# A change to a kernel

A Trainium2 kernel in raw Bass. Each change is traced through the code before it is run; then its result is given, and at the end why.

## The inputs

From the reference program:

~~~python
D_MODEL = 1024
BATCH = 1
SEQ = 1024
DEPTH = 1
DEC_BATCH = 8
DEC_SEQ = 16
PAST_LEN = 256
CHUNK = 64
QBLOCK = 128
HEAD_DIM = 64
N_HEADS = D_MODEL // HEAD_DIM
GROUP_HEADS = N_HEADS // 4
SB_HEADS = GROUP_HEADS
SWA_HEADS = GROUP_HEADS
SWA_KV_HEADS = max(1, SWA_HEADS // 2)
SWA_GROUP = SWA_HEADS // SWA_KV_HEADS
WINDOW = 128
DIFF_HEADS = GROUP_HEADS
DIFF_QK_DIM = HEAD_DIM // 2
FOX_HEADS = GROUP_HEADS
D_FF = 4 * D_MODEL
PLE_DIM = 256
NUM_BUCKETS = 32
MAX_DISTANCE = 128
T5_HEADS = SWA_HEADS + DIFF_HEADS
RMS_EPS = 1e-6
NEG_INF = -1e30
IN_WIDTHS = ((SB_HEADS * HEAD_DIM,) * 3
             + (SWA_HEADS * HEAD_DIM, SWA_KV_HEADS * HEAD_DIM, SWA_KV_HEADS * HEAD_DIM)
             + (DIFF_HEADS * HEAD_DIM,) * 3
             + (FOX_HEADS * HEAD_DIM,) * 3
             + (FOX_HEADS,))
D_IN = sum(IN_WIDTHS)
kernel_name = "hybrid_streaming_encoder_step"
_drawn_inputs = setup_inputs
def setup_inputs(seed: int = 0) -> dict:
    key = jax.random.key(seed)
    ks = jax.random.split(key, 26)
    nrm = lambda k, shape, sc: jax.random.normal(k, shape, jnp.float32) * sc
    wk = min(WINDOW, PAST_LEN)
    return {
        "x_prompt": nrm(ks[0], (BATCH, SEQ, D_MODEL), 1.0),
        "x_sample": nrm(ks[1], (DEC_BATCH, DEC_SEQ, D_MODEL), 1.0),
        "cache_a_kv": nrm(ks[2], (DEPTH, DEC_BATCH, PAST_LEN, 2, SB_HEADS, HEAD_DIM), 1.0),
        "cache_b_kv": nrm(ks[3], (DEPTH, DEC_BATCH, wk, 2, SWA_KV_HEADS, HEAD_DIM), 1.0),
        "cache_c_kv": nrm(ks[4], (DEPTH, DEC_BATCH, PAST_LEN, 2, DIFF_HEADS, HEAD_DIM), 1.0),
        "cache_d_kv": nrm(ks[5], (DEPTH, DEC_BATCH, PAST_LEN, 2, FOX_HEADS, HEAD_DIM), 1.0),
        "cache_d_logf": jax.nn.log_sigmoid(2.0 + nrm(ks[6], (DEPTH, DEC_BATCH, PAST_LEN, FOX_HEADS), 0.5)),
        "p_prompt": nrm(ks[7], (DEPTH, BATCH, SEQ, PLE_DIM), 1.0),
        "p_sample": nrm(ks[8], (DEPTH, DEC_BATCH, DEC_SEQ, PLE_DIM), 1.0),
        "g_attn": 1.0 + nrm(ks[9], (DEPTH, D_MODEL), 0.05),
        "w_in": nrm(ks[10], (DEPTH, D_MODEL, D_IN), D_MODEL ** -0.5),
        "b_f": 2.0 + nrm(ks[11], (DEPTH, FOX_HEADS), 0.1),
        "swa_sinks": nrm(ks[12], (DEPTH, SWA_HEADS), 0.5),
        "lam_q": nrm(ks[13], (DEPTH, 2, DIFF_QK_DIM), 0.1),
        "lam_k": nrm(ks[14], (DEPTH, 2, DIFF_QK_DIM), 0.1),
        "diff_gain": 1.0 + nrm(ks[15], (DEPTH, HEAD_DIM), 0.05),
        "rel_bias": nrm(ks[16], (NUM_BUCKETS, T5_HEADS), 0.1),
        "w_out": nrm(ks[17], (DEPTH, D_MODEL, D_MODEL), D_MODEL ** -0.5),
        "g_mlp": 1.0 + nrm(ks[18], (DEPTH, D_MODEL), 0.05),
        "w_up": nrm(ks[19], (DEPTH, D_MODEL, D_FF), D_MODEL ** -0.5),
        "w_down": nrm(ks[20], (DEPTH, D_FF, D_MODEL), D_FF ** -0.5),
        "w_ple_gate": nrm(ks[21], (DEPTH, D_MODEL, D_MODEL), D_MODEL ** -0.5),
        "w_ple_proj": nrm(ks[22], (DEPTH, PLE_DIM, D_MODEL), PLE_DIM ** -0.5),
        "g_final": 1.0 + nrm(ks[23], (D_MODEL,), 0.05),
    }
def setup_inputs(seed=0):
    import zlib
    import numpy as np
    out = dict(_drawn_inputs(seed))
    spreads = {}
    factors = {'cache_d_logf': 6.569, 'swa_sinks': 8.0, 'lam_q': 3.683, 'lam_k': 6.49, 'diff_gain': 3.221}
    for name, (base, spread) in spreads.items():
        noise = np.random.default_rng([zlib.crc32(name.encode()), seed]).standard_normal(out[name].shape)
        drawn = base * np.exp(spread * noise) if base else spread * noise
        out[name] = __import__('jax').numpy.asarray(drawn.astype(out[name].dtype))
    for name, factor in factors.items():
        out[name] = (out[name] * factor).astype(out[name].dtype)
    return out
~~~

## The kernel

This version passes the check below. Parts that the changes do not touch are left out, as marked.

~~~python
from contextlib import ExitStack
import concourse.bass as bass
from concourse import mybir
F32 = mybir.dt.float32
F32R = mybir.dt.float32r
ALU = mybir.AluOpType
ACT = mybir.ActivationFunctionType
AX = mybir.AxisListType
P = 128
D = 1024
SEQ = 1024
DEC_B, DEC_S, PAST = 8, 16, 256
# ... lines 13 to 15 left out
HD = 64
# ... lines 17 to 27 left out
BAND = 384
# ... lines 29 to 32 left out
Q_COL = {"A": 0, "B": 768, "C": 1280, "D": 2048}
K_COL = {"A": 256, "B": 1024, "C": 1536, "D": 2304}
V_COL = {"A": 512, "B": 1152, "C": 1792, "D": 2560}
GROUPS = "ABCD"
DF_COL = 2816
def encoder(nc, i, o):
    with ExitStack() as ctx:
        def sem(name):
            return ctx.enter_context(nc.semaphore(name))
        proj = nc.dram_tensor("proj_rows", (TILES * P, D_IN), F32).ap()
        heads = nc.dram_tensor("head_rows", (TILES * P, D), F32).ap()
        toep = nc.dram_tensor("bias_rows", (8, P * BAND), F32).ap()
# ... lines 45 to 56 left out
        def w_load(sp, s, r, src, first=False):
            if not first:
                sp.wait_ge(w_lo, s - RAW + 1)
            sp.dma_start(wraw[:, r, 0:src.shape[-1]], src).then_inc(w_in[r], 16)
# ... lines 61 to 74 left out
        with ExitStack() as mem:
            def sb(name, shape, dt=F32):
                return mem.enter_context(nc.sbuf_tensor(name, shape, dt))
# ... lines 78 to 109 left out
        def turn(n, src, TP, half):
            if n:
                nc.tensor.wait_ge(x_lo, 2 * (n - 1) + half + 1)
            for k in range(4):
                last = nc.tensor.transpose(TP[half][:, k * P:(k + 1) * P], src[:, (4 * half + k) * P:(4 * half + k + 1) * P], ident)
# ... lines 115 to 125 left out
        with ExitStack() as mem:
            def sb(name, shape, dt=F32):
                return mem.enter_context(nc.sbuf_tensor(name, shape, dt))
# ... lines 129 to 268 left out
        with ExitStack() as mem:
            def sb(name, shape, dt=F32):
                return mem.enter_context(nc.sbuf_tensor(name, shape, dt))
# ... lines 272 to 288 left out
            with nc.Block() as block:
# ... lines 290 to 306 left out
                def _(act):
# ... lines 308 to 310 left out
                    nc.scalar.activation(ga[:, :, :], ga[:, :, :], ACT.Exp, scale=-1.0).then_inc(z_a, 1)
                    act.wait_ge(z_a, 2)
                    nc.scalar.activation(ga[:, :, :], ga[:, :, :], ACT.Ln, bias=1.0).then_inc(z_a, 1)
                @block.vector
                def _(dve):
# ... lines 316 to 327 left out
                    for n, (src, dst) in enumerate(((fp, fps), (fs, fss))):
                        dve.wait_ge(z_v, 5)
                        nc.vector.tensor_tensor_scan(dst[:, :], src[:, :], src[:, :], 0.0, ALU.add, ALU.min).then_inc(z_v, 1)
# ... lines 331 to 352 left out
        with ExitStack() as mem:
            def sb(name, shape, dt=F32):
                return mem.enter_context(nc.sbuf_tensor(name, shape, dt))
            W = 1024
# ... lines 357 to 371 left out
            pr = [sb(f"probs{x}", [P, W]) for x in range(4)]
            cs = [sb(f"log_weights{x}", [P, W]) for x in range(2)]
# ... lines 374 to 378 left out
            st_ = sb("stats", [P, 64])
# ... lines 380 to 382 left out
            S = [mem.enter_context(nc.psum_tensor(f"scores{x}", [P, W], F32)) for x in range(2)]
            TB = [mem.enter_context(nc.psum_tensor(f"turns{x}", [P, 512], F32)) for x in range(3)]
            OP = mem.enter_context(nc.psum_tensor("outs", [P, 512], F32))
# ... lines 386 to 388 left out
            NAMES = {
                "rows_in": "loads of a head's queries and keys", "job_in0": "other loads of the even head", "job_in1": "loads of the odd head",
# ... lines 391 to 393 left out
                "a_abs": "A: |z|", "a_exp": "A: exp(-|z|)", "a_ln": "A: ln(1 + exp(-|z|))",
                "a_sp": "A: softplus(z)", "a_sum": "A: summed from the newest key back",
                "a_logw": "A: log weights, the scores have been read", "a_ready": "A: weights can be transposed",
                "b_max": "B: negated row maximum without the sink", "m_ready": "B, C, D: a unit's negated row maximum",
                "e_ready": "B, C, D: a unit's exponentials, its scores have been read",
                "b_sink": "B: the sink's exponential",
                "c_recip": "C: 1 / the second map's row sum", "c_lam": "C: the second map's factor",
                "f_gates": "D: the sample's gates, queries less keys", "f_ready": "D: with their mask", "f_scores": "D: scores with gates",
                "twice": "VectorE: rows of keys or queries stand twice",
                "prep_hi": "ScalarE: the high part of turned keys or queries",
                "c_ready": "C: weights can be transposed",
                "bd_ready": "GpSimd: the sample's weights for new keys, spread", "ot_full": "PE: the sample's output, turned",
                "ot_read": "it is in SBUF", "o_full": "PE: a tile's output is in PSUM", "o_read": "it is in SBUF",
                "o_sum": "B: row sum with the sink", "o_recip": "B, C, D: 1 / row sum",
                "n_sq": "C: squared outputs", "n_sum": "C: their sums", "n_mean": "C: mean squares", "n_ln": "C: their logs",
                "n_rstd": "C: 1 / rms", "n_scaled": "C: outputs scaled by it", "n_done": "C: the head's output is normed",
                "bias_near": "B, C: a head's near bias with its mask", "bias_ready": "B, C: a head's bias tiles",
# ... lines 411 to 415 left out
            def group(i):
                return JOBS[i // TILES][0]
# ... lines 418 to 423 left out
            def gated(i):
                return group(i) == "D" and not is_sample(i)
            def keys(i):
                n = P * (i % TILES + 1)
                if is_sample(i):
                    return P * cached(group(i)) + DEC_S
                return min(n, 2 * P) if group(i) == "B" else n
            def blocks(i):
                return cached(group(i)) + 1 if is_sample(i) else keys(i) // P
            def first_block(i):
                return i % TILES - keys(i) // P + 1
            UNITS = [(i, m) for i in range(NT) for m in range(2 if group(i) == "C" else 1)]
            UNIT = {u: n for n, u in enumerate(UNITS)}
            def tiles_before(i, groups):
                return sum(group(x) in groups for x in range(i))
            def units_before(u, groups):
                return sum(group(x) in groups for x, _ in UNITS[:u])
            def prep_chunks(job):
                c = cached(JOBS[job][0])
                return [("prep", job, "k", 0), ("prep", job, "k", 4), ("prep", job, "q", 0), ("prep", job, "q", 4), ("prep", job, "m", 0)] + \
                    [("prep", job, "c", x) for x in range(0, DEC_B * c, 4)]
            ORDER, AFTER = prep_chunks(0), {}
            for i_ in range(NT):
                ORDER += [("tile", i_, b) for b in range(0, blocks(i_), 4)]
                AFTER[i_] = []
                nxt, t_ = i_ // TILES + 1, i_ % TILES
                if nxt < len(JOBS) and t_ <= 4:
                    AFTER[i_] = prep_chunks(nxt)[2 * t_:2 * (t_ + 1)]
                ORDER += AFTER[i_]
            WHERE = {c: n for n, c in enumerate(ORDER)}
            PREP = {c: k for k, c in enumerate(c for c in ORDER if c[0] == "prep")}
            PREP_LIST, PREPS = list(PREP), len(PREP)
            def loads(g):
                return {"A": 2, "B": 12, "C": 12, "D": 4 + DEC_B}[g]
            per = {"rows_in": 16 * 3 * len(JOBS), "job_in0": 16 * sum(map(loads, GROUPS)), "turned": len(ORDER), "s_full": len(UNITS),
                   "b_max": 2 * TILES, "m_ready": len(UNITS) - 2 * TILES, "e_ready": len(UNITS) - 2 * TILES,
                   "bd_ready": len(JOBS), "ot_full": len(JOBS), "ot_read": len(JOBS), "o_full": NT, "o_read": NT,
                   "o_sum": 2 * TILES, "b_sink": 2 * TILES, "o_recip": 6 * TILES, "prep_hi": PREPS, "twice": PREPS,
                   "f_gates": 2, "f_ready": 2, "f_scores": 2 * SAMPLE, "bias_near": 4, "bias_ready": 4,
                   "stored0": 16 * 4, "stored1": 16 * 4}
            per["job_in1"] = per["job_in0"]
            per.update({f"read{x}": len(range(x, len(ORDER), 3)) for x in range(3)})
            per.update({n: 2 * TILES for n in NAMES if n[:2] in ("a_", "c_")})
            per.update({n: 2 for n in NAMES if n[:2] == "n_"})
            assert set(per) == set(NAMES)
            turn_of = {"j": 0}
            def at(name, k):
                return (NT if name == "o_full" else 1) + per[name] * turn_of["j"] + k
            def heads_loop(eng, body):
                with eng.Fori(0, 2) as j:
                    turn_of["j"] = j
                    body(j)
                turn_of["j"] = 2
            def wait_read(eng, n):
                eng.wait_ge(q[f"read{n % 3}"], at(f"read{n % 3}", n // 3 + 1))
            def wait_tile_turned(eng, i):
                last = WHERE[("tile", i, 4 * ((blocks(i) - 1) // 4))] + 1 if i >= 0 else 0
                eng.wait_ge(q["turned"], at("turned", last))
            def wait_weights(eng, i):
                g = group(i)
                if g in "AC":
                    name = "a_ready" if g == "A" else "c_ready"
                    eng.wait_ge(q[name], at(name, tiles_before(i, g) + 1))
                else:
# ... lines 488 to 495 stand in the diff
            def evacuate_tile(eng, copy, i):
                for b in range(0, blocks(i), 4):
                    n = WHERE[("tile", i, b)]
                    k = min(4, blocks(i) - b) * P
                    eng.wait_ge(q["turned"], at("turned", n + 1))
                    eng.wait_ge(q["o_full"], at("o_full", max(i - 1, 0)))
                    copy(pt[i % 2][:, b * P:b * P + k], TB[n % 3][:, 0:k]).then_inc(q[f"read{n % 3}"], 1)
            def scale(g):
                return 32 ** -0.5 if g == "C" else HD ** -0.5
            def low_rows(g):
                return (slice(32, 64), slice(96, 128)) if g == "C" else (slice(HD, 2 * HD),)
            def by_sequence(ap):
                return ap.rearrange("p (b n) -> p b n", b=DEC_B)
            def spread(e):
                return qz[:, e, :].rearrange("p (b c) -> p b c", b=DEC_B)[:, :, 0:DEC_S]
            def new_keys(ks_part, job):
                c = cached(JOBS[job][0])
                return ks_part[:, JOBS[job][1], :, P * c:P * c + DEC_S]
            def past_keys(ks_part, job, x):
                c = cached(JOBS[job][0])
                return ks_part[:, JOBS[job][1], x // c:x // c + 4 // c, 0:P * c]
            with nc.Block() as block:
                @block.sync
                def _(sp):
                    sp.dma_start(msk[:, :], i["consts"]).then_inc(a_in, 16)
                    sp.dma_start(lq[:, :], i["lam_q"].partition_broadcast(P)).then_inc(a_in, 16)
                    sp.dma_start(lk[:, :], i["lam_k"].partition_broadcast(P)).then_inc(a_in, 16)
                    sp.dma_start(dg[:, :], i["diff_gain"].partition_broadcast(P)).then_inc(a_in, 16)
                    sp.wait_ge(primed_sem, 1)
                    def body(j):
                        for job, (g, e) in enumerate(JOBS):
                            h = 2 * j + e
                            kvh = j if g == "B" else h
                            cache = i[f"cache_{g.lower()}_kv"]
                            nb = DEC_B * cached(g)
                            vcol = 128 if g == "B" else 256
                            done = q[f"job_in{e}"]
                            def rows_of(col, hh):
                                return proj[:, bass.ds(col + HD * hh, HD)].rearrange("(t p) d -> p t d", p=P)
                            def cache_of(col):
                                return cache[:, bass.ds(col + HD * kvh, HD)].rearrange("(s p) d -> p s d", p=P)
                            sp.wait_ge(q["twice"], at("twice", PREP[prep_chunks(job - 1)[-1]] + 1 if job else 0))
                            sp.dma_start(kr[:, :, :], rows_of(K_COL[g], kvh)).then_inc(q["rows_in"], 16)
                            sp.dma_start(qr[:, :, :], rows_of(Q_COL[g], h)).then_inc(q["rows_in"], 16)
                            sp.dma_start(kc[:, 0:nb, :], cache_of(0)).then_inc(q["rows_in"], 16)
                            sp.wait_ge(q["o_full"], at("o_full", TILES * (job - 1)))
                            sp.dma_start(vr[:, e, :, :], rows_of(V_COL[g], kvh)).then_inc(done, 16)
                            sp.dma_start(vc[:, e, 0:nb, :], cache_of(vcol)).then_inc(done, 16)
                            if g in "BC":
                                hb = h + (4 if g == "C" else 0)
                                src = toep[bass.ds(hb, 1), 127:127 + P * (BAND - 1)].rearrange("o (p c) -> (o p) c", p=P)
                                sp.dma_start(bi[:, e, :], src[:, 0:2 * P]).then_inc(done, 16)
                                src = toep[bass.ds(hb, 1), 127:127 + DEC_S * (BAND - 1)].rearrange("o (p c) -> (o p) c", p=DEC_S)
                                for b in range(DEC_B):
                                    sp.dma_start(bs[b * DEC_S:(b + 1) * DEC_S, e, 0:P + DEC_S], src[:, 0:P + DEC_S]).then_inc(done, 16)
                                src = i["rel_bias"][15, bass.ds(hb, 1)] if g == "C" else i["swa_sinks"][bass.ds(h, 1)]
                                sp.dma_start(hs[:, e:e + 1], src.partition_broadcast(P)).then_inc(done, 16)
                            if g == "D":
                                sp.dma_start(cs[e][:, :], fcum_p[bass.ds(h, 1), :].partition_broadcast(P)).then_inc(done, 16)
                                sp.dma_start(fq[:, e, :], fcum_q[bass.ds(h, 1), :, :].rearrange("o p t -> (o p) t")).then_inc(done, 16)
                                for b in range(DEC_B):
                                    own = slice(b * DEC_S, (b + 1) * DEC_S)
                                    sp.dma_start(bs[own, e, :], fcum_s[b, bass.ds(h, 1), :].partition_broadcast(DEC_S)).then_inc(done, 16)
                    heads_loop(sp, body)
                @block.gpsimd
                def _(pool):
                    for name in NAMES:
                        pool.sem_inc(q[name], NT if name == "o_full" else 1)
                    pool.sem_inc(primed_sem, 1)
                    pool.wait_ge(a_in, 64)
                    def copies(j):
                        half, new = SEQ // 2, P // 2
                        for g, col in (("a", 256), ("c", 1536), ("d", 2304)):
                            yield o[f"{g}_kv_prompt"][bass.ds(j * half, half), :], proj[bass.ds(j * half, half), col:col + 512]
                            yield o[f"{g}_kv_sample"][bass.ds(j * new, new), :], proj[bass.ds(j * new + SEQ, new), col:col + 512]
                        yield o["b_kv_prompt"][bass.ds(j * new, new), :], proj[bass.ds(j * new + SEQ - P, new), 1024:1280]
                        seqs = DEC_B // 2
                        bout = o["b_kv_sample"].rearrange("(b n) c -> b n c", b=DEC_B)[bass.ds(j * seqs, seqs)]
                        yield bout[:, 0:P - DEC_S, :], i["cache_b_kv"].rearrange("(b n) c -> b n c", b=DEC_B)[bass.ds(j * seqs, seqs), DEC_S:P, :]
                        yield bout[:, P - DEC_S:P, :], proj[bass.ds(j * new + SEQ, new), 1024:1280].rearrange("(b n) c -> b n c", b=seqs)
                    def spread_new(job):
                        s = job * TILES + SAMPLE
                        n = keys(s)
                        wait_weights(pool, s)
                        nc.gpsimd.tensor_tensor(bd[:, :].rearrange("p (b n) -> p b n", b=DEC_B),
                                                probs(s)[:, n - DEC_S:n].unsqueeze(1).broadcast_to((P, DEC_B, DEC_S)),
                                                msk[:, C_BK:C_BK + P].rearrange("p (b n) -> p b n", b=DEC_B),
                                                ALU.mult).then_inc(q["bd_ready"], 1)
                    def body(j):
                        rows_out = list(copies(j))
                        for job in range(len(JOBS)):
                            spread_new(job)
                            for dst, src in rows_out[2 * job:2 * job + 2]:
                                nc.gpsimd.dma_start(dst, src).then_inc(kv_out, 16)
                    heads_loop(pool, body)
                    pool.wait_ge(kv_out, 2 * 16 * 9)
                @block.scalar
                def _(act):
                    nc.scalar.preload_act_table_set("natural_log_exp_and_others")
                    act.wait_ge(a_set, 3)
                    nc.scalar.activation(lam[:, 2:4], lam[:, 0:2], ACT.Exp).then_inc(a_set, 1)
                    act.wait_ge(primed_sem, 1)
                    def prep(chunk):
                        _, job, what, x = chunk
                        g, e = JOBS[job]
                        n, c = WHERE[chunk], cached(g)
                        bank = TB[n % 3]
                        act.wait_ge(q["turned"], at("turned", n + 1))
                        if what == "k":
                            last = nc.scalar.copy(kt[0][:, e, x * P:(x + 4) * P], bank[:, :])
                        elif what == "q":
                            last = nc.scalar.mul(qt[:, e, x * P:(x + 4) * P], bank[:, :], scale(g))
                        elif what == "m":
                            nc.scalar.copy(new_keys(ks[0], job), by_sequence(bank[:, 0:P]))
                            last = nc.scalar.mul(spread(e), by_sequence(bank[:, P:2 * P]), scale(g))
                        else:
                            last = nc.scalar.copy(past_keys(ks[0], job, x), bank[:, :].rearrange("p (b n) -> p b n", b=4 // c))
                        last.then_inc(q["prep_hi"], 1)
                    def softplus(i):
                        k = tiles_before(i, "A") + 1
                        b, z = pr[2 + i % 2][:, 0:keys(i)], S[UNIT[(i, 0)] % 2][:, 0:keys(i)]
                        act.wait_ge(q["s_full"], at("s_full", UNIT[(i, 0)] + 1))
                        nc.scalar.activation(b, z, ACT.Abs).then_inc(q["a_abs"], 1)
                        act.wait_ge(q["a_abs"], at("a_abs", k))
                        nc.scalar.activation(b, b, ACT.Exp, scale=-1.0).then_inc(q["a_exp"], 1)
                        act.wait_ge(q["a_exp"], at("a_exp", k))
# ... lines 622 to 641 stand in the diff
                        nc.scalar.activation(st_[:, 52:52 + TILES], st_[:, 52:52 + TILES], ACT.Ln).then_inc(q["n_ln"], 1)
                        act.wait_ge(q["n_ln"], at("n_ln", e + 1))
                        nc.scalar.activation(st_[:, 52:52 + TILES], st_[:, 52:52 + TILES], ACT.Exp, scale=-0.5).then_inc(q["n_rstd"], 1)
                    def store(j, job):
                        g, e = JOBS[job]
                        if g == "C":
                            norm(e)
                            act.wait_ge(q["n_done"], at("n_done", e + 1))
                        else:
                            act.wait_ge(q["o_read"], at("o_read", TILES * (job + 1)))
                        act.dma_start(heads[:, bass.ds(256 * GROUPS.index(g) + HD * (2 * j + e), HD)].rearrange("(t p) d -> p t d", p=P),
                                      ob[:, e, :, :]).then_inc(q[f"stored{e}"], 16)
                    def body(j):
                        for chunk in prep_chunks(0):
                            prep(chunk)
                        softplus(0)
                        for s in range(NT + 4):
                            if 1 <= s <= NT and group(s - 1) == "A":
                                stick_weights(s - 1)
                            ahead = s < NT and group(s) == "A"
                            if ahead and s >= 2:
                                for chunk in AFTER[s - 2]:
                                    prep(chunk)
                            if s + 1 < NT and group(s + 1) == "A":
                                softplus(s + 1)
                            if s < NT and group(s) != "A":
                                exponentials(s)
                            if 2 <= s < NT + 2 and group(s - 2) != "A":
                                evacuate_tile(act, nc.scalar.copy, s - 2)
                            if 2 <= s < NT + 2 and not ahead:
                                for chunk in AFTER[s - 2]:
                                    prep(chunk)
                            if 2 <= s < NT + 2 and is_sample(s - 2):
                                act.wait_ge(q["ot_full"], at("ot_full", (s - 2) // TILES + 1))
                                nc.scalar.copy(ot[:, :], OP[0:HD, P:2 * P]).then_inc(q["ot_read"], 1)
                            if s >= 4 and is_sample(s - 4):
                                store(j, (s - 4) // TILES)
                    heads_loop(act, body)
                    for e in range(2):
                        act.wait_ge(q[f"stored{e}"], 1 + 2 * per[f"stored{e}"])
                @block.vector
                def _(dve):
                    nc.vector.memset(qz[:, :, :].bitcast(F32), 0.0).then_inc(a_set, 1)
                    dve.wait_ge(a_in, 64)
                    nc.vector.tensor_tensor(lp[:, :], lq[:, :], lk[:, :], ALU.mult).then_inc(a_set, 1)
                    dve.wait_ge(a_set, 2)
                    nc.vector.tensor_reduce(lam[:, 0:2], lp[:, :].rearrange("p (m d) -> p m d", m=2), AX.X, ALU.add).then_inc(a_set, 1)
                    dve.wait_ge(a_set, 4)
                    nc.vector.scalar_tensor_tensor(lam[:, 0:1], lam[:, 2:3], LAM_INIT, lam[:, 3:4], ALU.add, ALU.subtract).then_inc(a_set, 1)
                    dve.wait_ge(a_set, 5)
                    nc.vector.tensor_scalar(lam[:, 1:2], lam[:, 0:1], -1.0, None, ALU.mult).then_inc(a_set, 1)
                    nc.vector.tensor_scalar(dg[:, :], dg[:, :], 1.0 - LAM_INIT, None, ALU.mult).then_inc(a_set, 1)
                    dve.wait_ge(a_set, 7)
                    dve.wait_ge(primed_sem, 1)
                    def twice(chunk):
                        _, job, what, x = chunk
                        g, e = JOBS[job]
                        k = PREP[chunk]
                        pieces = [(kr, SAMPLE, 1), (qr, SAMPLE, 1)] if what == "m" else [({"k": kr, "q": qr, "c": kc}[what], x, 4)]
                        if (what, x) == ("k", 0):
                            dve.wait_ge(q["rows_in"], at("rows_in", 16 * 3 * (job + 1)))
                        dve.wait_ge(q["turned"], at("turned", WHERE[PREP_LIST[k - TW]] + 1 if k >= TW else 0))
                        d = HD // 2 if g == "C" else HD
                        y0 = 0
                        for src, y, ny in pieces:
                            last = nc.vector.tensor_copy(tw[:, k % TW, y0:y0 + ny, :].rearrange("p y (m u d) -> p (y m) u d", u=2, d=d),
                                                         src[:, y:y + ny, :].rearrange("p y (m d) -> p (y m) d", d=d).unsqueeze(2)
                                                         .broadcast_to((P, ny * HD // d, 2, d)))
                            y0 += ny
                        last.then_inc(q["twice"], 1)
                    def prep(chunk):
                        _, job, what, x = chunk
                        g, e = JOBS[job]
                        n, c = WHERE[chunk], cached(g)
                        bank = TB[n % 3]
                        dve.wait_ge(q["prep_hi"], at("prep_hi", PREP[chunk] + 1))
                        if what == "k":
                            last = nc.vector.tensor_tensor(kt[1][:, e, x * P:(x + 4) * P], bank[:, :], kt[0][:, e, x * P:(x + 4) * P], ALU.subtract)
                        elif what == "q":
                            for rows_ in low_rows(g):
                                lo = qt[rows_, e, x * P:(x + 4) * P]
                                last = nc.vector.scalar_tensor_tensor(lo, bank[rows_, :], scale(g), lo, ALU.mult, ALU.subtract)
                        elif what == "m":
                            nc.vector.tensor_tensor(new_keys(ks[1], job), by_sequence(bank[:, 0:P]), new_keys(ks[0], job), ALU.subtract)
                            for rows_ in low_rows(g):
                                last = nc.vector.scalar_tensor_tensor(spread(e)[rows_], by_sequence(bank[rows_, P:2 * P]), scale(g),
                                                                      spread(e)[rows_], ALU.mult, ALU.subtract)
                        else:
                            last = nc.vector.tensor_tensor(past_keys(ks[1], job, x), bank[:, :].rearrange("p (b n) -> p b n", b=4 // c),
                                                           past_keys(ks[0], job, x), ALU.subtract)
                        last.then_inc(q[f"read{n % 3}"], 1)
                    def sample_gates(job):
                        e = JOBS[job][1]
                        job_loaded(dve, job)
                        nc.vector.tensor_scalar(bs[:, e, :], bs[:, e, :], fq[:, e, SAMPLE:TILES], -1.0, ALU.subtract, ALU.mult).then_inc(q["f_gates"], 1)
                        dve.wait_ge(q["f_gates"], at("f_gates", e + 1))
                        new = bs[:, e, PAST:PAST + DEC_S]
                        nc.vector.tensor_tensor(new, new, msk[:, C_TCA:C_TCA + DEC_S], ALU.add).then_inc(q["f_ready"], 1)
                    def bias(job):
                        g, e = JOBS[job]
                        k = job - 2 + 1
                        job_loaded(dve, job)
                        m = C_BM if g == "B" else C_CM
                        if g == "B":
                            nc.vector.tensor_scalar(nhs[:, e:e + 1], hs[:, e:e + 1], -1.0, None, ALU.mult).then_inc(q["bias_near"], 1)
                            dve.wait_ge(q["bias_near"], at("bias_near", k))
                            nc.vector.tensor_tensor(bi[:, e, :], bi[:, e, :], msk[:, m:m + 2 * P], ALU.add).then_inc(q["bias_ready"], 1)
                        else:
                            nc.vector.scalar_tensor_tensor(bi[:, e, :], bi[:, e, :], hs[:, e:e + 1], msk[:, m:m + 2 * P],
                                                           ALU.subtract, ALU.add).then_inc(q["bias_near"], 1)
                            nc.vector.tensor_scalar(bs[:, e, 0:P + DEC_S], bs[:, e, 0:P + DEC_S], hs[:, e:e + 1], None, ALU.subtract).then_inc(q["bias_ready"], 1)
                    def stick_breaking(i):
                        n, x, k = keys(i), i % 2, tiles_before(i, "A")
                        b, c, z = pr[2 + x][:, 0:n], cs[x][:, 0:n], S[UNIT[(i, 0)] % 2][:, 0:n]
                        dve.wait_ge(q["a_ln"], at("a_ln", k + 1))
                        nc.vector.scalar_tensor_tensor(b, z, 0.0, b, ALU.max, ALU.add).then_inc(q["a_sp"], 1)
                        dve.wait_ge(q["a_sp"], at("a_sp", k + 1))
                        dve.wait_ge(q["a_ready"], at("a_ready", max(k - 1, 0)))
                        nc.vector.tensor_tensor_scan(c[:, ::-1], b[:, ::-1], b[:, ::-1], 0.0, ALU.add, ALU.max).then_inc(q["a_sum"], 1)
                        dve.wait_ge(q["a_sum"], at("a_sum", k + 1))
                        nc.vector.tensor_tensor(c, z, c, ALU.subtract).then_inc(q["a_logw"], 1)
                    def maximum(i):
                        g, x, n = group(i), i % 2, keys(i)
                        for m in range(2 if g == "C" else 1):
                            u = UNIT[(i, m)]
                            col = 24 + 2 * x + m if g == "C" else x
# ... lines 768 to 775 stand in the diff
                            if g != "B":
                                nc.vector.tensor_reduce(st_[:, col:col + 1], src[:, 0:n], AX.X, ALU.max, negate=True).then_inc(q["m_ready"], 1)
                                continue
                            nc.vector.tensor_reduce(st_[:, 40 + i % 4:41 + i % 4], S[u % 2][:, 0:n], AX.X, ALU.max, negate=True).then_inc(q["b_max"], 1)
                            dve.wait_ge(q["b_max"], at("b_max", tiles_before(i, "B") + 1))
                            nc.vector.tensor_tensor(st_[:, col:col + 1], st_[:, 40 + i % 4:41 + i % 4], nhs[:, odd(i):odd(i) + 1], ALU.min).then_inc(q["m_ready"], 1)
                    def combine(i):
                        x, n, k = i % 2, keys(i), tiles_before(i, "C") + 1
                        p0, p1, sums = pr[2 * x][:, 0:n], pr[2 * x + 1][:, 0:n], 28 + 2 * (i % 4)
                        dve.wait_ge(q["e_ready"], unit_at("e_ready", i, 1))
                        nc.vector.reciprocal(st_[:, 16 + x:17 + x], st_[:, sums + 1:sums + 2]).then_inc(q["c_recip"], 1)
                        dve.wait_ge(q["c_recip"], at("c_recip", k))
                        nc.vector.scalar_tensor_tensor(st_[:, 18 + x:19 + x], st_[:, sums:sums + 1], lam[:, 1:2], st_[:, 16 + x:17 + x],
                                                       ALU.mult, ALU.mult).then_inc(q["c_lam"], 1)
                        dve.wait_ge(q["c_lam"], at("c_lam", k))
                        nc.vector.scalar_tensor_tensor(p0, p1, st_[:, 18 + x:19 + x], p0, ALU.mult, ALU.add).then_inc(q["c_ready"], 1)
                    def out(i):
                        g, e, t, x = group(i), odd(i), i % TILES, i % 2
                        dst, src, rsum = ob[:, e, t, :], OP[:, HD * x:HD * (x + 1)], st_[:, 8 + i % 4:9 + i % 4]
                        dve.wait_ge(q["o_full"], at("o_full", i + 1))
                        if t == 0:
                            dve.wait_ge(q[f"stored{e}"], at(f"stored{e}", 16 * (i // TILES // 2)))
                        if g == "A":
                            nc.vector.tensor_copy(dst, src).then_inc(q["o_read"], 1)
                            return
                        if g == "C":
                            rsum = st_[:, 28 + 2 * (i % 4):29 + 2 * (i % 4)]
                        dve.wait_ge(q["e_ready"], unit_at("e_ready", i, 0))
                        if g == "B":
                            nc.vector.tensor_tensor(st_[:, 44 + i % 4:45 + i % 4], rsum, st_[:, 12 + i % 4:13 + i % 4], ALU.add).then_inc(q["o_sum"], 1)
                            dve.wait_ge(q["o_sum"], at("o_sum", tiles_before(i, "B") + 1))
                            rsum = st_[:, 44 + i % 4:45 + i % 4]
                        nc.vector.reciprocal(st_[:, 48 + i % 4:49 + i % 4], rsum).then_inc(q["o_recip"], 1)
                        dve.wait_ge(q["o_recip"], at("o_recip", tiles_before(i, "BCD") + 1))
                        nc.vector.tensor_scalar(dst, src, st_[:, 48 + i % 4:49 + i % 4], None, ALU.mult).then_inc(q["o_read"], 1)
                    def norm(job):
                        e = JOBS[job][1]
                        x, ssq = ob[:, e, :, :], st_[:, 52:52 + TILES]
                        dve.wait_ge(q["o_read"], at("o_read", TILES * (job + 1)))
                        nc.vector.tensor_tensor(osq[:, :, :], x, x, ALU.mult).then_inc(q["n_sq"], 1)
                        dve.wait_ge(q["n_sq"], at("n_sq", e + 1))
                        nc.vector.tensor_reduce(ssq, osq[:, :, :], AX.X, ALU.add).then_inc(q["n_sum"], 1)
                        dve.wait_ge(q["n_sum"], at("n_sum", e + 1))
                        nc.vector.tensor_scalar(ssq, ssq, 1.0 / HD, EPS, ALU.mult, ALU.add).then_inc(q["n_mean"], 1)
                        dve.wait_ge(q["n_rstd"], at("n_rstd", e + 1))
                        nc.vector.tensor_tensor(x, x, ssq.unsqueeze(2).broadcast_to((P, TILES, HD)), ALU.mult).then_inc(q["n_scaled"], 1)
                        dve.wait_ge(q["n_scaled"], at("n_scaled", e + 1))
                        nc.vector.tensor_tensor(x, x, dg[:, :].unsqueeze(1).broadcast_to((P, TILES, HD)), ALU.mult).then_inc(q["n_done"], 1)
                    def body(j):
                        first = prep_chunks(0)
                        for k in range(len(first) + 2):
                            if k < len(first):
                                twice(first[k])
                            if k >= 2:
                                prep(first[k - 2])
                        for s in range(NT + 4):
                            if s < NT:
                                (stick_breaking if group(s) == "A" else maximum)(s)
# ... lines 834 to 837 left out
                            if 1 <= s <= NT and group(s - 1) == "C":
                                combine(s - 1)
                            if 2 <= s < NT + 2 and group(s - 2) == "A":
# ... lines 841 to 845 left out
                            if s % TILES == 6 and nxt < len(JOBS) and JOBS[nxt][0] != "A":
                                (sample_gates if JOBS[nxt][0] == "D" else bias)(nxt)
                            if s >= 4 and is_sample(s - 4) and group(s - 4) == "C":
# ... lines 849 to 851 left out
                def _(pe):
# ... lines 853 to 866 left out
                    def added(i):
                        g, e, n = group(i), odd(i), keys(i)
                        if is_sample(i) and g == "D":
                            return [(0, bs[:, e, :])]
                        if g in "AD":
                            if is_sample(i):
                                return [(n - DEC_S, msk[:, C_TSA:C_TSA + DEC_S])]
                            m = C_SA if g == "A" else C_CA
# ... lines 875 to 881 left out
                    def scores(i):
                        g, e, t, n, job = group(i), odd(i), i % TILES, keys(i), i // TILES
# ... lines 884 to 891 left out
                        for m in range(2 if g == "C" else 1):
                            u = UNIT[(i, m)]
                            if u < 2:
                                pe.wait_ge(q["e_ready"], at("e_ready", 0))
                            elif group(UNITS[u - 2][0]) == "A":
                                pe.wait_ge(q["a_logw"], at("a_logw", tiles_before(UNITS[u - 2][0], "A") + 1))
                            else:
                                pe.wait_ge(q["e_ready"], unit_at("e_ready", *UNITS[u - 2]))
                            own = slice(HD * m, HD * m + HD) if g == "C" else slice(0, P)
                            dst = S[u % 2]
# ... lines 902 to 917 left out
                    def turn_tile(i):
                        wait_weights(pe, i)
                        src = probs(i)
                        for b in range(0, blocks(i), 4):
                            n = WHERE[("tile", i, b)]
                            wait_read(pe, n - 3)
                            for y in range(b, min(b + 4, blocks(i))):
                                block_src = src[:, y * P:(y + 1) * P]
                                if is_sample(i) and y == cached(group(i)):
# ... lines 927 to 930 left out
                    def values(i):
                        e, nb, c = odd(i), blocks(i), cached(group(i))
# ... lines 933 to 993 left out
        with ExitStack() as mem:
            def sb(name, shape, dt=F32):
                return mem.enter_context(nc.sbuf_tensor(name, shape, dt))
# ... lines 997 to 1112 left out
        with ExitStack() as mem:
            def sb(name, shape, dt=F32):
                return mem.enter_context(nc.sbuf_tensor(name, shape, dt))
# ... lines 1116 to 1122 left out
            def blocks_loop(eng, body):
                body(0, True, False)
                with eng.Fori(1, NFB - 1) as b:
# ... lines 1126 to 1254 left out
        with ExitStack() as mem:
            def sb(name, shape, dt=F32):
                return mem.enter_context(nc.sbuf_tensor(name, shape, dt))
# ... lines 1258 to 1272 left out
            g_full, l_full, sig_d, gl_d, h_d = (sem("ple_" + n) for n in ("gate_full", "proj_full", "sigmoid", "gated", "h_added"))
# ... lines 1274 to 1439 left out
~~~

## The check

Each version is built for the chip and then run in the instruction-level simulator with its race detector on. The run must end, and the outputs must be finite and agree with the reference within bounds. A version can fail by a data race, a semaphore race, a deadlock, NaN or inf, wrong values, a read of memory that it has not written, or a refusal by the build. The simulator fills memory that was never written with NaN and refuses most reads of bytes that still belong to an earlier tile.

## Change 1, to the kernel above

~~~diff
--- before.py
+++ after.py
@@ -488,8 +488,13 @@
                     eng.wait_ge(q["e_ready"], at("e_ready", units_before(UNIT[(i, 0)], "BCD") + 1))
             def unit_at(name, i, m):
                 return at(name, units_before(UNIT[(i, m)], "BCD") + 1)
+            def weight_buffers(i):
+                x = i % 2
+                return {"A": (x, 2 + x), "C": (2 * x, 2 * x + 1)}.get(group(i), (i % 4,))
+            def wait_weights_free(eng, i):
+                wait_tile_turned(eng, max((k for k in range(i) if set(weight_buffers(k)) & set(weight_buffers(i))), default=-1))
             def probs(i):
-                return pr[i % 2] if group(i) == "A" else pr[2 * (i % 2)]
+                return pr[weight_buffers(i)[0]]
             def job_loaded(eng, job):
                 e = JOBS[job][1]
                 eng.wait_ge(q[f"job_in{e}"], at(f"job_in{e}", 16 * sum(loads(JOBS[x][0]) for x in range(e, job + 1, 2))))
@@ -622,20 +627,20 @@
                         nc.scalar.activation(b, b, ACT.Ln, bias=1.0).then_inc(q["a_ln"], 1)
                     def stick_weights(i):
                         act.wait_ge(q["a_logw"], at("a_logw", tiles_before(i, "A") + 1))
-                        wait_tile_turned(act, i - 2)
+                        wait_weights_free(act, i)
                         nc.scalar.activation(pr[i % 2][:, 0:keys(i)], cs[i % 2][:, 0:keys(i)], ACT.Exp).then_inc(q["a_ready"], 1)
                     def exponentials(i):
                         g, x, n = group(i), i % 2, keys(i)
                         for m in range(2 if g == "C" else 1):
                             mx, sm = (24 + 2 * x + m, 28 + 2 * (i % 4) + m) if g == "C" else (x, 8 + i % 4)
-                            src = pr[2 * x] if gated(i) else S[UNIT[(i, m)] % 2]
+                            src = probs(i) if gated(i) else S[UNIT[(i, m)] % 2]
                             act.wait_ge(q["m_ready"], unit_at("m_ready", i, m))
                             if m == 0:
-                                wait_tile_turned(act, i - 2)
+                                wait_weights_free(act, i)
                             if g == "B":
                                 nc.scalar.activation(st_[:, 12 + i % 4:13 + i % 4], hs[:, odd(i):odd(i) + 1], ACT.Exp,
                                                      bias=st_[:, mx:mx + 1]).then_inc(q["b_sink"], 1)
-                            nc.scalar.activation(pr[2 * x + m][:, 0:n], src[:, 0:n], ACT.Exp, bias=st_[:, mx:mx + 1],
+                            nc.scalar.activation(pr[weight_buffers(i)[m]][:, 0:n], src[:, 0:n], ACT.Exp, bias=st_[:, mx:mx + 1],
                                                  accum_out=st_[:, sm:sm + 1]).then_inc(q["e_ready"], 1)
                     def norm(e):
                         act.wait_ge(q["n_mean"], at("n_mean", e + 1))
@@ -768,8 +773,8 @@
                             dve.wait_ge(q["s_full"], at("s_full", u + 1))
                             src = S[u % 2]
                             if gated(i):
-                                wait_tile_turned(dve, i - 2)
-                                src = pr[2 * x]
+                                wait_weights_free(dve, i)
+                                src = probs(i)
                                 nc.vector.scalar_tensor_tensor(src[:, 0:n], S[u % 2][:, 0:n], fq[:, odd(i), i % TILES:i % TILES + 1], cs[odd(i)][:, 0:n],
                                                                ALU.add, ALU.subtract).then_inc(q["f_scores"], 1)
                                 dve.wait_ge(q["f_scores"], at("f_scores", sum(gated(y) for y in range(i + 1))))
~~~

### Trace

1. Hunks in order.
- Hunk 1 adds `weight_buffers(i)`: A gets `(x, 2 + x)`, C gets `(2 * x, 2 * x + 1)`, B and D get `(i % 4,)`. It adds `wait_weights_free`, a wait on `q["turned"]` for the latest earlier tile that shares a buffer. `probs(i)` becomes the first entry.
- Hunk 2 (ScalarE): `stick_weights` and `exponentials` use the new wait. The exponentials read and write `pr[...]` by the new map.
- Hunk 3 (VectorE): for gated D tiles, `maximum` uses the new wait and writes `probs(i)`.
- No semaphore, shape or PSUM bank is added. B and D weights move from `pr[0]`/`pr[2]` to all four buffers.

2. Constants. The definitions of `TILES` and `JOBS` are left out, but the printed uses fix them. `fq[:, e, SAMPLE:TILES]` is a per-partition scalar, so SAMPLE = TILES - 1. The projected rows are 1024 + 128, so TILES = 9. `bias` counts k = job - 1 against 4 increments for jobs 2 to 5. `per` has two jobs per group, and stores go by `i // TILES // 2`. Jobs are therefore A, A, B, B, C, C, D, D with NT = 72: A is tiles 0 to 17, B 18 to 35, C 36 to 53, D 54 to 71.

3. `stick_weights`, A tiles. Tile 0 has no earlier sharer, so `default=-1` gives `last = 0` and a wait on the base value. Tile 1 uses (1,3) and shares nothing with tile 0's (0,2). Tile 2 shares with tile 0, and tile 17 with tile 15. The wait is always i - 2, as it was before the change. `softplus(i)` still writes `pr[2 + i % 2]`, which matches the second entry. Its last reader before reuse is the scan of tile i - 2. `act.wait_ge(q["a_logw"], ...)` in `stick_weights(i - 2)` comes earlier on ScalarE than `softplus(i)`, and `a_logw` follows `a_sum` on VectorE. This closes.

4. A to B. Tile 18 uses `pr[2]`; the latest sharer is tile 16 (0,2), so the wait is for tile 16 turned. That buffer was tile 16's softplus scratch, whose reads ended before `a_logw` of tile 16, which ScalarE awaited at s = 17. Tile 19 uses `pr[3]`, sharer 17; the scratch of 17 was finished through `a_logw` at s = 18. Tile 20 uses `pr[0]`, sharer 16. Tile 21 uses `pr[1]`, sharer 17. Could the wait of tile 19 at s = 19 stall, since it is for tile 17? PE needs `a_ready` of tile 17, raised by `stick_weights(17)` at s = 18 on ScalarE, before that wait. No cycle.

5. Inside B. Tile 22 uses `pr[2]`, sharer 18; tile 26 is a sample, also `pr[2]`, sharer 22. GpSimd's `spread_new` reads `probs(s)`, so it follows the map. Its read of the sample's weights has to precede the turn of the last block. PE's wait on `bd_ready` should stand in lines 927 to 930, which are left out; the change does not touch them.

6. B to C. Tile 36 takes (0,1). Tiles 32 to 35 hold buffers 0, 1, 2, 3, so the latest sharer is 33. `turned` rises in PE order, so tile 33 turned covers 32 as well. Tile 37 takes (2,3), sharer 35, which also covers 34. Both are safe overwrites, and each is a tile whose `e_ready` ScalarE raised long before.

7. Inside C. Tile 38 shares (0,1) with 36. `combine(36)` reads both buffers and raises `c_ready`. PE turns tile 36 only after `eng.wait_ge(q[name], at(name, tiles_before(i, g) + 1))`, so tile 36 turned implies both reads done. Progress at s = 38 on ScalarE needs `combine(36)`, which VectorE issued at s = 37; nothing on VectorE before that waits for tile 36 turned. Tile 53, the sample of job 5, takes (2,3), and its sharer is 51.

8. C to D, the first gated tile. i = 54 is prompt tile 0 of job 6; `gated(54)` is true. `54 % 4 = 2`, so its buffer is `pr[2]`. Which earlier tile shares it? Tile 53 is C with x = 1, buffers `(2, 3)`, so the intersection is {2} and the max is k = 53, that is i - 1. The old code wrote `pr[0]` here and waited for tile 52.

9. Can VectorE meet that wait? Its body at s = 54 begins with `(stick_breaking if group(s) == "A" else maximum)(s)`. That is `maximum(54)`, which executes `wait_weights_free(dve, i)`: `turned` must reach `WHERE[("tile", 53, 0)] + 1` (tile 53's blocks fit in one chunk, whatever the cached count of C: PAST 256 gives 2 + 1 blocks).
PE raises that value in `turn_tile(53)`, whose first line is `wait_weights(pe, i)`. For C this is `c_ready` at `tiles_before(53, "C") + 1` = 17 + 1 = 18 for this trip. VectorE has by then issued `combine(36)` to `combine(52)`, 17 increments. The eighteenth is `combine(53)`, printed as `if 1 <= s <= NT and group(s - 1) == "C": combine(s - 1)`, reached only at s = 54, after `maximum(54)`.

10. Is there an escape? Lines 834 to 837 are left out, but they stand after the `maximum` call, so they are behind the blocked wait too. `c_ready` has `2 * TILES` = 18 increments per trip, all used by the 18 combines, so no other source can supply the eighteenth. `turned` cannot reach the value by other chunks, because the target is counted in `ORDER`: every chunk before tile 53's is already counted in WHERE, and PE must pass `turn_tile(53)` to raise the rest. Should PE's order differ from ORDER, the wait would lose its meaning, but `evacuate_tile` relies on the same count. The cycle is VectorE (`maximum(54)`) waiting for PE (`turn_tile(53)`) waiting for VectorE (`combine(53)`).

11. Remaining places. ScalarE's `exponentials(54)` waits for `m_ready` of tile 54, which never comes, so it joins the stall. Tile 55 takes `pr[3]`, sharer 53, i - 2, which would be fine. Tile 56 takes `pr[0]`, sharer 52; tile 58 takes `pr[2]`, sharer 54. At the end of trip j = 0, tiles 70 and 71 hold `pr[2]` and `pr[3]`, and `softplus(0)` of the next trip comes after ScalarE's `evacuate_tile` of tile 71, which waits for its turn. No race there. All operands remain SBUF or PSUM slices of the same shapes, with no new space.

12. Weighing. The map protects every buffer against overwriting, and no data race shows. The fault is over-tight ordering at one boundary: the four-way index of tile 54 lands on a buffer of the immediately preceding C tile, and its wait sits in front of the instruction that finishes that tile. It happens in the first trip of the loop, on every schedule. Forecast: the run stops at tile 54 with VectorE and PE each waiting for the other.

Verdict before the run: it deadlocks (chance of passing: 3 in 100).

### Result

The version deadlocked.

~~~text
DeadlockException: Deadlock detected!
simulate(): machine quiescent with 7 timeline(s) still parked — deadlock:
  Core 0: PE waits for ACT, ACT waits for DVE, DVE waits for PE.
  The program has branches, so an instruction said to be still to come may never run.
  Core 0: PE is stuck at I-8505 (EventSemaphore, just before kernel.py:947): att_read0 (Sem142) is 43 and must be >= 44. ACT I-3120 (TensorCopy, kernel.py:507) adds 1 on each pass of its loop, and ACT is stuck in that loop at I-3825; 54 more instructions would add to it.
  Core 0: ACT is stuck at I-3825 (RegisterAlu, just before kernel.py:643): att_m_ready (Sem154) is 55 and must be >= 56. DVE I-4777 (TensorTensor, kernel.py:786) adds 1 on each pass of its loop, and DVE is stuck in that loop at I-5934; 71 more instructions would add to it.
  Core 0: DVE is stuck at I-5934 (TensorScalarPtr, kernel.py:778): att_turned (Sem141) is 129 and must be >= 130. PE I-6467 (Matmult, kernel.py:870) adds 1 on each pass of its loop, and PE is stuck in that loop at I-8505; 163 more instructions would add to it.
  Core 0: SP is stuck at I-14262 (FusedRegOps, just before kernel.py:547): att_o_full (Sem168) is 124 and must be >= 126. PE I-6613 (Matmult, kernel.py:947) adds 1 on each pass of its loop, and PE is stuck in that loop at I-8505; 71 more instructions would add to it.
  Core 0: PL is stuck at I-2670 (TensorTensor, kernel.py:585): att_c_ready (Sem164) is 18 and must be >= 19. DVE I-5328 (TensorScalarPtr, kernel.py:796) adds 1 on each pass of its loop, and DVE is stuck in that loop at I-5934; 17 more instructions would add to 
~~~

## Trying a fix

Steps 8 and 9 hold: `att_turned` 129 of 130 is tile 53's turn, `att_m_ready` 55 of 56 is tile 54's maximum. PE stops even earlier, on `att_read0` 43. Moving `combine` cannot suffice, because ACT also waits; tile 54 needs a buffer outside `pr[2]` and `pr[3]`.

~~~diff
--- before.py
+++ after.py
@@ -491,5 +491,5 @@
             def weight_buffers(i):
                 x = i % 2
-                return {"A": (x, 2 + x), "C": (2 * x, 2 * x + 1)}.get(group(i), (i % 4,))
+                return {"A": (x, 2 + x), "C": (2 * x, 2 * x + 1), "D": ((i + 2) % 4,)}.get(group(i), (i % 4,))
             def wait_weights_free(eng, i):
                 wait_tile_turned(eng, max((k for k in range(i) if set(weight_buffers(k)) & set(weight_buffers(i))), default=-1))
~~~

D tiles 54 to 57 now take buffers 0, 1, 2, 3 and wait for C tiles 52, 52, 53, 53, never for i - 1. A to B and B to C also stay at i - 2 or older, and four-way rotation survives. The next trip starts after the last D tile is turned. No count or space changes; the risk is a left-out line that relied on the old wait for tile i - 2. Chance of passing: 90 in 100.

The patched version passed the check.

The pass confirms that the new D map clears the deadlock and that no race shows; the patched version was not run on a chip. The patch cures the fault and gives up nothing of the four-way rotation. The forecast's "The next trip starts after the last D tile is turned" is false for SP: its first loads there wait only for `at("twice", 0)`. It is false for GpSimd too, whose last `wait_weights` of a trip waits for `e_ready` and not for a turn. It holds for ScalarE's `softplus(0)`, which the buffers need.

## Why change 1 failed

A wait must not stand before instructions that it needs, on its own engine or through another. The rule comes from the code: each engine's waits hold back all that follows them. Before the change, `wait_tile_turned(dve, i - 2)` with `pr[2 * x]` kept the wait two tiles back. A chip would hang too; the Trainium skill's page on debugging hangs lists unsatisfiable semaphore waits as a cause.

The trace in hindsight. The verdict was right. Steps 8 and 9 decided it.

Step 11's "so it joins the stall" is true but says too little: ACT is a link of the reported cycle, because `exponentials(54)` stands before its evacuation of tile 52. Step 12's "VectorE and PE each waiting for the other" is false for the stop reached: PE waits for ACT. The two-engine cycle of step 10 is a real dependency, but PE had not come to it.

Step 5 rested on left-out lines for `bd_ready`, and step 2 inferred TILES = 9, which the count of `att_m_ready` fits.

To carry over. When a change derives a wait from buffer sharing, compute the latest sharer at every boundary between groups. Then check whether the waiting engine still has to issue work that the wait needs, or holds up another engine that does; the immediately preceding tile is the likeliest place.
